# A change to a kernel

A Trainium2 kernel in raw Bass. Each change is traced through the code before it is run; then its result is given, and at the end why.

## The inputs

From the reference program:

~~~python
D_MODEL = 1024
BATCH = 1
SEQ = 256
DEPTH = 2
N_A_LAYERS = DEPTH // 2
N_B_LAYERS = DEPTH - N_A_LAYERS
EPS = 1e-6
HG_EXPAND = 128
HG_HEADS = D_MODEL // HG_EXPAND
HG_DK = D_MODEL // HG_HEADS
HG_DV = D_MODEL // HG_HEADS
HG_CHUNK = 64
DIL_GROUPS = ((128, 1), (512, 4), (2048, 16))
N_GROUPS = len(DIL_GROUPS)
HEAD_DIM = 128
KV_PER_GROUP = 2
Q_PER_KV = 2
Q_WIDTH = N_GROUPS * KV_PER_GROUP * Q_PER_KV * HEAD_DIM
KV_WIDTH = N_GROUPS * KV_PER_GROUP * HEAD_DIM
ATT_OUT_WIDTH = KV_PER_GROUP * Q_PER_KV * HEAD_DIM
ROT_DIM = HEAD_DIM // 4
ROPE_THETA = 500000.0
Q_BLOCK = 128
PEER_HEADS = 8
PEER_TOPK = 16
N_KEYS = 128
N_EXPERTS = N_KEYS * N_KEYS
PEER_DKEY = 256
PEER_CHUNK = 128
kernel_name = "yoco_hgrn2_dilated_attn_peer"
_drawn_inputs = setup_inputs
def setup_inputs(seed: int = 0) -> dict:
    key = jax.random.key(seed)
    ks = jax.random.split(key, 20)
    nrm = jax.random.normal
    D = D_MODEL
    return {
        "x": nrm(ks[0], (BATCH, SEQ, D), jnp.float32),
        "hgrn_norm": 1.0 + 0.02 * nrm(ks[1], (N_A_LAYERS, D), jnp.float32),
        "hgrn_w_in": nrm(ks[2], (N_A_LAYERS, D, 4 * D), jnp.float32) * D ** -0.5,
        "hgrn_lb_logits": 0.1 * nrm(ks[3], (N_A_LAYERS + 1, D), jnp.float32),
        "hgrn_out_norm": 1.0 + 0.02 * nrm(ks[4], (N_A_LAYERS, HG_DV), jnp.float32),
        "hgrn_w_out": nrm(ks[5], (N_A_LAYERS, D, D), jnp.float32) * D ** -0.5,
        "kv_norm": 1.0 + 0.02 * nrm(ks[6], (D,), jnp.float32),
        "w_kv": nrm(ks[7], (D, 2 * KV_WIDTH), jnp.float32) * D ** -0.5,
        "k_norm": 1.0 + 0.02 * nrm(ks[8], (HEAD_DIM,), jnp.float32),
        "attn_norm": 1.0 + 0.02 * nrm(ks[9], (N_B_LAYERS, D), jnp.float32),
        "w_q": nrm(ks[10], (N_B_LAYERS, D, Q_WIDTH), jnp.float32) * D ** -0.5,
        "q_norm": 1.0 + 0.02 * nrm(ks[11], (N_B_LAYERS, HEAD_DIM), jnp.float32),
        "w_o": nrm(ks[12], (N_B_LAYERS, ATT_OUT_WIDTH, D), jnp.float32) * ATT_OUT_WIDTH ** -0.5,
        "ffn_norm": 1.0 + 0.02 * nrm(ks[13], (DEPTH, D), jnp.float32),
        "peer_w_q": nrm(ks[14], (DEPTH, D, PEER_HEADS * PEER_DKEY), jnp.float32) * D ** -0.5,
        "peer_sub_keys": nrm(ks[15], (DEPTH, 2, N_KEYS, PEER_DKEY // 2), jnp.float32) * (PEER_DKEY // 2) ** -0.5,
        "peer_u": nrm(ks[16], (DEPTH, N_EXPERTS, D), jnp.float32) * D ** -0.5,
        "peer_v": nrm(ks[17], (DEPTH, N_EXPERTS, D), jnp.float32) * PEER_HEADS ** -0.5,
    }
def setup_inputs(seed=0):
    import zlib
    import numpy as np
    out = dict(_drawn_inputs(seed))
    spreads = {}
    factors = {'kv_norm': 5.058, 'k_norm': 6.104, 'attn_norm': 7.297, 'q_norm': 6.089}
    for name, (base, spread) in spreads.items():
        noise = np.random.default_rng([zlib.crc32(name.encode()), seed]).standard_normal(out[name].shape)
        drawn = base * np.exp(spread * noise) if base else spread * noise
        out[name] = __import__('jax').numpy.asarray(drawn.astype(out[name].dtype))
    for name, factor in factors.items():
        out[name] = (out[name] * factor).astype(out[name].dtype)
    return out
~~~

## The kernel

This version passes the check below. Parts that the changes do not touch are left out, as marked.

~~~python
import concourse.bass as bass
from concourse import mybir
from contextlib import ExitStack
F32 = mybir.dt.float32
U32 = mybir.dt.uint32
U8 = mybir.dt.uint8
ALU = mybir.AluOpType
ACT = mybir.ActivationFunctionType
AX = mybir.AxisListType
P = 128
D = 1024
KT_D = D // P
TILES = 2
EPS = 1e-6
HG_HEADS = D // P
# ... lines 16 to 24 left out
TOPK = 16
PART = 2
PARTS = ((0, 1), (1, 1), (2, 2), (4, 2), (6, 2))
N_KEYS = 128
N_EXPERTS = N_KEYS * N_KEYS
PHASES = 4
RING = 8
# ... lines 32 to 47 stand in the diff
LAYER_ROWS = ((*range(W_IN, W_KV), *range(W_P0, W_P1)), (*range(W_KV, W_P0), *range(W_P1, W_END)))
LENT, AHEAD = 7, 3
LENT_FIRST = W_KV
# ... lines 51 to 53 left out
    for layer, t in ((0, 0), (0, 1), (1, 0), (1, 1)):
# ... lines 55 to 68 left out
CHUNKS, HOMES, RINGED, KEPT = place_chunks()
GAIN_ROWS = 5
ROW_HG, ROW_KV, ROW_ATT, ROW_F0, ROW_F1 = range(GAIN_ROWS)
GAIN_HG = GAIN_KV = 0
GAIN_F0 = GAIN_F1 = 1
# ... lines 74 to 80 left out
class Chain:
    def __init__(self, engine, sem):
        self.engine, self.sem, self.n, self.base, self.step = engine, sem, 0, 0, None
    def tick(self, ins):
        self.n += 1
        ins.then_inc(self.sem, 1)
    def link(self, ins):
        self.tick(ins)
        self.engine.wait_ge(self.sem, self.base + self.n if self.step is None else self.step + (self.base + self.n))
# ... lines 90 to 94 left out
def later_half(a, level):
    return a.rearrange("p (b s w) -> p b s w", s=2, w=P >> level)[:, :, 1, :]
class Count:
# ... lines 98 to 103 stand in the diff
        self.met = {}
# ... lines 105 to 107 left out
def build(nc, x_d, wall_d, gains_d, lb_d, headg_d, rope_d, amask_d, lmask_d, ident_d, iota_d, skt_d,
          u_d, v_d, out_d):
    ctx = ExitStack()
    with ctx:
        def sb(name, shape, dt=F32):
            return ctx.enter_context(nc.sbuf_tensor(name, shape, dt))
        def sem(name):
            return ctx.enter_context(nc.semaphore(name))
        u_ring = sb("u_ring", [P, RING, D])
        v_ring = sb("v_ring", [P, RING, D])
        lent = [ring[:, 2 * n:2 * n + 2, :].rearrange("p r d -> p (r d)") for ring in (u_ring, v_ring)
                for n in range(RING // 2)][0:LENT]
# ... lines 120 to 126 stand in the diff
        headg = sb("headg", [P, 3, HD])
        lbl = sb("lbl", [P, 2, HG_HEADS])
        lb_a = sb("lb_a", [P, HG_HEADS])
# ... lines 130 to 136 stand in the diff
        idx_all = sb("idx_all", [P, PHASES * SLOTS], U32)
        gate_all = sb("gate_all", [P, PHASES * SLOTS])
# ... lines 139 to 141 left out
        qT, kT, bT, eT, qe, ke, gi, raw, on, sT, vi, state = (part(n * D, D) for n in range(12))
# ... lines 143 to 160 left out
        xr = sb("xr", [P, TILES])
# ... lines 162 to 168 left out
        ci = sb("ci", [P, PART, TOPK], U32)
        ab = sb("ab", [P, PART, 2, TOPK], U32)
# ... lines 171 to 184 stand in the diff
        bank = [pb("bank0", 512), pb("bank1", 512)]
        tr = pb("tr", D)
        scp = pb("scp", D)
# ... lines 188 to 192 left out
        w_in = [sem(f"w_in{r}") for r in range(WRING)]
# ... lines 194 to 199 left out
        bank_read = sem("bank_read")
        u_in = [sem(f"u_in{r}") for r in range(RING)]
        v_in = [sem(f"v_in{r}") for r in range(RING)]
        u_used = sem("u_used")
        v_used = sem("v_used")
        idx_ready = sem("idx_ready")
        zi_ready = sem("zi_ready")
        ez_ready = sem("ez_ready")
# ... lines 208 to 214 stand in the diff
        act_side = sem("act_side")
# ... lines 216 to 223 left out
        pair_read = sem("pair_read")
# ... lines 225 to 227 left out
        pv_done = sem("pv_done")
# ... lines 229 to 246 stand in the diff
                yield from route(phase)
            parts = {}
# ... lines 249 to 265 left out
        def _(sp):
# ... lines 267 to 273 stand in the diff
                src = wall_d[CHUNKS[n]]
                kind, at = HOMES[n]
                if kind == "ring":
                    if at >= WRING:
                        sp.wait_ge(w_used, WRING + RINGED[at - WRING] + 1)
                    sp.dma_start(w_ring[:, at % WRING, :], src).then_inc(w_in[at % WRING], 16)
                elif kind == "lent":
                    sp.dma_start(lent[at], src).then_inc(lent_in[2 * at // RING], 16)
                elif kind == "ahead":
                    sp.dma_start(ahead[at], src).then_inc(ahead_in, 16)
                elif n in KEPT[0::2]:
                    if n > KEPT[0]:
                        sp.wait_ge(w_used, WRING + KEPT[1] + 1)
                    sp.dma_start(kept[:, :], src).then_inc(kept_in, 16)
# ... lines 288 to 291 left out
            for dst, src in ((on, lmask_d), (headg[:, :, :], headg_d), gain(GAIN_F0, ROW_F0), (skt[:, :, :, :], skt_d),
                             (iota[:, :], iota_d), (h[:, 1, :], x_d[1]), gain(GAIN_ATT, ROW_ATT)):
                sp.dma_start(dst, src).then_inc(later_in, 16)
# ... lines 295 to 298 left out
            at = LENT_FIRST + RING
# ... lines 300 to 302 left out
            sp.wait_ge(mixed, TILES)
            for dst, src in ((amask, amask_d), gain(GAIN_KV, ROW_KV), (rope[:, :, :, :], rope_d)):
                sp.dma_start(dst, src).then_inc(late_in, 16)
            for t in range(TILES):
                stream(at, W_P0 - W_KV)
                at += W_P0 - W_KV
                if t == 0:
                    sp.wait_ge(acc_read, 1)
                    dst, src = gain(GAIN_F1, ROW_F1)
                    sp.dma_start(dst, src).then_inc(gain_in, 16)
# ... lines 313 to 315 left out
            sp.wait_ge(acc_read, PHASES - 1)
            sp.dma_start(out_d[0], h[:, 0, :]).then_inc(stored, 16)
            for c in range(2):
                s = slice(c * 512, (c + 1) * 512)
                sp.wait_ge(acc_read, PHASES + c)
# ... lines 321 to 323 left out
        def _(pool):
            nc.gpsimd.memset(qe, 0.0).then_inc(cleared, 1)
            nc.gpsimd.memset(sT, 0.0).then_inc(cleared, 1)
            pool.sem_inc(u_used, RING)
            pool.sem_inc(v_used, 1 + RING)
            def fetch(ring, table, arrived, n, r):
                slot = n * RING + r
                chunk = r // 2 + (RING // 2 if ring is v_ring else 0)
                if n == 0 and chunk < LENT:
# ... lines 333 to 342 stand in the diff
            for n in range(PHASES * ROUNDS):
                if n % GROUPS == 0:
                    pool.wait_ge(idx_ready, n // GROUPS + 1)
# ... lines 346 to 350 left out
        def _(dve):
# ... lines 352 to 354 left out
            link, tick = chain.link, chain.tick
            count = Count()
            def tt(out, a, b, op):
                return V.tensor_tensor(out, a, b, op)
            def wait_next(sem, n=1):
                dve.wait_ge(sem, count.next(sem.name, n))
# ... lines 361 to 394 left out
            def pair_is_read():
                dve.sem_inc(pair_read, 1)
# ... lines 397 to 410 left out
            def hgrn(t):
                token_rsqrt(t)
                if t == 0:
                    dve.wait_ge(consts_in, 16 * EARLY)
# ... lines 415 to 422 stand in the diff
                wait_next(projected)
# ... lines 424 to 453 left out
                for level in range(LEVELS + 1):
                    if level < LEVELS:
# ... lines 456 to 458 left out
                        link(decay(level + 1, 0, k_dst, kT))
                        dve.sem_inc(operands, 1)
# ... lines 461 to 466 stand in the diff
                    count.pairs += 1
                    if level:
# ... lines 469 to 482 left out
                def gates(c):
                    s = slice(c * 512, (c + 1) * 512)
# ... lines 485 to 490 stand in the diff
                    b3 = heads_of(bT)
                    link(tt(heads_of(eT), b3[:, :, P - 1:P].to_broadcast([P, HG_HEADS, P]), b3, ALU.subtract))
# ... lines 493 to 515 left out
                count.pairs += 1
                if t == 0:
# ... lines 518 to 524 stand in the diff
                cos, sin = (rope[:, t, m:m + 1, :].to_broadcast([P, n, HALF_ROT]) for m in range(2))
                tick(tt(rp[:, 0, 0:n, :], x1, cos, ALU.mult))
# ... lines 527 to 536 left out
            def attention(t):
                if t == 0:
                    dve.wait_ge(late_in, 16 * LATE)
                dve.wait_ge(acc_read, t + 1)
# ... lines 541 to 566 stand in the diff
                        link(V.reciprocal(rt[:, j:j + 1], den[:, j - 1:j]))
# ... lines 568 to 579 left out
                dve.sem_inc(bank_read, 1)
# ... lines 581 to 587 stand in the diff
                        (link if op is ops[-1] and m is of[-1] else tick)(op(m))
            def key_part(p):
                lo, heads = PARTS[p]
                if p < 3:
                    wait_next(projected)
                pairs = [(n, a) for n in range(heads) for a in range(2)]
                sc = lambda m: s_all[:, lo + m[0], m[1], :]
                first = lambda a, m: a[:, m[0], m[1], 0:8]
                last = lambda a, m: a[:, m[0], m[1], 8:16]
# ... lines 597 to 605 left out
            def pair_part(phase, p):
                layer, t = PHASE_OF[phase]
                lo, heads = PARTS[p]
                dve.wait_ge(transposed, count.normed)
                hot_n = hot[:, 0:2 * heads * TOPK, :]
                each([lambda n: V.max(cs[:, n, 0:8], cand[:, n, :])], range(heads))
# ... lines 612 to 619 stand in the diff
                tick(V.tensor_scalar(ab[:, 0:heads, 0, :], ci[:, 0:heads, :], 4, None, ALU.logical_shift_right))
                link(V.tensor_scalar(ab[:, 0:heads, 1, :], ci[:, 0:heads, :], TOPK - 1, None, ALU.bitwise_and))
                link(V.tensor_copy(abf[:, 0:heads, :, :], ab[:, 0:heads, :, :]))
                link(tt(hot_n, over(abf[:, 0:heads, :, :].rearrange("p n a k -> p (n a k)"), TOPK),
                        iota[:, :].unsqueeze(1).to_broadcast([P, 2 * heads * TOPK, TOPK]), ALU.is_equal))
                h4 = hot_n.rearrange("p (m k) n -> p m k n", k=TOPK)
# ... lines 626 to 646 stand in the diff
                    dve.wait_ge(gain_in, 16)
                for first, width, of, _ in PIECES[layer]:
                    s = slice(first, first + width)
                    count.chunks += of
                    dve.wait_ge(w_used, WRING + count.chunks)
                    hc = h[:, t, s]
# ... lines 653 to 659 stand in the diff
                dve.sem_inc(mixed, 1)
                token_rsqrt(t)
                link(V.tensor_copy(xr[:, t:t + 1], rs[:, 0:1]))
# ... lines 663 to 689 stand in the diff
                return (attention if layer else hgrn)(t)
            def gather(phase, lo, hi):
                layer, t = PHASE_OF[phase]
                first = phase * ROUNDS + lo
                def round_of(i, n):
# ... lines 695 to 704 stand in the diff
                    gate = (first + n) * RING
                    gate = gate_all[:, gate:gate + RING] if i is None else gate_all[:, bass.ds(i * (GROUPS * RING) + gate, RING)]
# ... lines 707 to 709 left out
                    rows.link(tt(zi[:, c], zi[:, c], z[:, c], ALU.mult))
                    dve.sem_inc(zi_ready, 1)
# ... lines 712 to 725 stand in the diff
                        for n in range(GROUPS):
                            round_of(i, n)
                    rows.leave((hi - lo) // GROUPS)
                else:
# ... lines 730 to 749 stand in the diff
            dve.wait_ge(x_in, 16)
            run(gather, mixer, route)
        @block.scalar
        def _(act):
            A = nc.scalar
            chain = Chain(act, act_side)
            link, tick = chain.link, chain.tick
            count = Count()
            def wait_next(sem, n=1):
                act.wait_ge(sem, count.next(sem.name, n))
# ... lines 760 to 772 left out
            def take_bank(chunks, *moves):
                count.chunks += chunks
                act.wait_ge(w_used, WRING + count.chunks)
                source = bank[count.banks % 2]
# ... lines 777 to 779 left out
                act.sem_inc(bank_read, 1)
# ... lines 781 to 835 left out
            def attention(t):
# ... lines 837 to 846 left out
                tokens = slice(t * P, (t + 1) * P)
# ... lines 848 to 866 left out
                count.banks += 1
                take_transposes((xT[:, 0:4, :].rearrange("p n t -> p (n t)"), tr[:, 0:512]))
# ... lines 869 to 882 stand in the diff
                def queries(c):
                    take_bank(2, (qpT[layer][:, 4 * c:4 * c + 4, :].rearrange("p n t -> p (n t)"), 0, 512, ACT.Copy, 1.0))
                def scores(c):
# ... lines 886 to 889 left out
                    act.sem_inc(bank_read, 1)
                    count.banks += 1
                def head(n):
# ... lines 893 to 897 left out
                    act.sem_inc(bank_read, 1)
                    count.banks += 1
                    act.sem_inc(projected, 1)
                for first, width, _, at in PIECES[layer]:
                    take_transposes((xT[:, first // P:(first + width) // P, :].rearrange("p n t -> p (n t)"),
                                     tr[:, at:at + width]))
# ... lines 904 to 916 stand in the diff
                yield rest(phase)
            def mixer(phase):
                layer, t = PHASE_OF[phase]
                return (attention if layer else hgrn)(t)
            def gather(phase, lo, hi):
                first = phase * ROUNDS + lo
                def round_of(i, n):
# ... lines 924 to 929 stand in the diff
                        tick(A.activation(h[:, earlier, 0:512], acc[:, 0:512], ACT.Copy))
                        link(A.activation(h[:, earlier, 512:D], acc[:, 512:D], ACT.Copy))
                        act.sem_inc(acc_read, 1)
# ... lines 933 to 941 stand in the diff
                        for n in range(GROUPS):
# ... lines 943 to 950 left out
        def _(pe):
            M = nc.tensor.matmul
            count = Count()
            def wait_next(sem, n=1):
                pe.wait_ge(sem, count.next(sem.name, n))
            def transpose(blocks):
                if count.transposes:
                    pe.wait_ge(transposes_read, count.transposes)
# ... lines 959 to 965 stand in the diff
                wait_next(to_transpose)
                transpose(blocks)
            def transpose_part(blocks, n, at):
                wait_next(to_transpose)
                pe.wait_ge(transposes_read, count.transposes - min(n, 1))
# ... lines 971 to 986 stand in the diff
                kind, at = HOMES[n]
                if kind == "ring":
                    pe.wait_ge(w_in[at % WRING], 16 * (at // WRING + 1))
                    return w_ring[:, at % WRING, :]
                if kind == "lent":
                    pe.wait_ge(lent_in[2 * at // RING], 16 * LENT_OF[2 * at // RING])
# ... lines 993 to 996 left out
                pe.wait_ge(kept_in, 16 * (at + 1))
# ... lines 998 to 1003 left out
            def lent_read(chunks):
                pe.wait_ge(w_used, WRING + LENT_FIRST + chunks)
# ... lines 1006 to 1024 left out
            def hgrn(t):
                def scores(level):
                    wait_next(operands)
                    if count.pairs >= 2:
                        pe.wait_ge(pair_read, count.pairs - 1)
# ... lines 1030 to 1059 left out
                pe.wait_ge(pair_read, count.pairs)
# ... lines 1061 to 1070 left out
                if t == 0:
                    wait_next(to_transpose)
# ... lines 1073 to 1079 stand in the diff
                for c in range(2):
                    transpose_part(width(on)[4 * c:4 * c + 4], c, c * 512)
# ... lines 1082 to 1098 left out
            def attention(t):
# ... lines 1100 to 1115 left out
                def score(j):
                    pe.wait_ge(pair_read, count.pairs)
# ... lines 1118 to 1145 left out
                yield
# ... lines 1147 to 1163 stand in the diff
                    turn_of[c] = count.banks
                def scores(c):
                    out = take_turn()
                    pe.wait_ge(bank_read, turn_of[c])
# ... lines 1168 to 1171 left out
                def head(n):
# ... lines 1173 to 1186 left out
                    pe.wait_ge(bank_read, turn)
# ... lines 1188 to 1190 left out
                head(0)
# ... lines 1192 to 1204 stand in the diff
                return (attention if layer else hgrn)(t)
            level_buffers = ((qe, ke), (xn[:, :], raw))
            def gather(phase, lo, hi):
# ... lines 1208 to 1231 stand in the diff
                            round_of(i, n)
                else:
# ... lines 1234 to 1248 stand in the diff
    import numpy as np
# ... lines 1250 to 1260 left out
    gains = np.stack([get["hgrn_norm"][0], get["kv_norm"], get["attn_norm"][0], get["ffn_norm"][0], get["ffn_norm"][1]])
    headg = np.ascontiguousarray(np.broadcast_to(
        np.stack([get["hgrn_out_norm"][0], get["k_norm"], get["q_norm"][0]])[None], (P, 3, HD)))
    lbl = get["hgrn_lb_logits"].reshape(2, HG_HEADS, P).transpose(2, 0, 1)
    skt = get["peer_sub_keys"].transpose(3, 0, 1, 2)
    tokens = TILES * P
# ... lines 1267 to 1278 left out
    for level in range(1, LEVELS + 1):
        w = P >> level
        level_masks.append((i // (2 * w) == j // (2 * w)) & ((i // w) % 2 == 1) & ((j // w) % 2 == 0))
    lmask = np.stack(level_masks, 1).astype(np.float32).reshape(P, -1)
    iota = np.ascontiguousarray(np.broadcast_to(np.arange(TOPK, dtype=np.float32), (P, TOPK)))
    nc = bacc.Bacc("TRN2", target_bir_lowering=False, num_devices=1)
# ... lines 1285 to 1291 stand in the diff
        args.append(nc.dram_tensor(f"in_{name}", a.shape, mb.dt.from_np(a.dtype), kind="ExternalInput").ap())
    args.append(nc.dram_tensor("out_0", (TILES, P, D), mb.dt.float32, kind="ExternalOutput").ap())
# ... lines 1294 to 1296 left out
~~~

## The check

Each version is built for the chip and then run in the instruction-level simulator with its race detector on. The run must end, and the outputs must be finite and agree with the reference within bounds. A version can fail by a data race, a semaphore race, a deadlock, NaN or inf, wrong values, a read of memory that it has not written, or a refusal by the build. The simulator fills memory that was never written with NaN and refuses most reads of bytes that still belong to an earlier tile.

## Change 1, to the kernel above

~~~diff
--- before.py
+++ after.py
@@ -32,16 +32,15 @@
 GROUPS = TOPK // RING
 ROUNDS = HEADS * GROUPS
 SLOTS = HEADS * TOPK
-WRING = 4
+WRING = 3
 CHUNK = 2048
-LAST_ROWS = 5
-VECTOR_ROUNDS, VECTOR_ROWS = (*range(12, 16), *range(28, 32), *range(44, 48)), 2
+PACK = 4
+TOK = P // PACK
 GELU_CUBE = 0.044715
 GELU_SCALE = 0.7978845608028654
 LOWEST = -3.0e38
 EARLY, LATER, LATE = 3, 7, 3
 ROW_LINKS = 4
-PSUM_ROUNDS = 6
 PIECES = (((0, 512, 2, 0), (512, 256, 1, 512), (768, 256, 1, 0)), ((0, 512, 1, 0), (512, 512, 1, 512)))
 RSQRT_SEED = float(0x5F3759DF)
 W_IN, W_OUT, W_KV, W_Q, W_O, W_P0, W_P1, W_END = 0, 16, 20, 26, 32, 34, 42, 50
@@ -98,6 +97,8 @@
     def __init__(self):
         self.chunks = 0
         self.banks = 0
+        self.parts = 0
+        self.alone = -1
         self.transposes = 0
         self.normed = 0
         self.pairs = 0
@@ -120,7 +121,8 @@
         kept = sb("kept", [P, CHUNK])
         w_ring = sb("w_ring", [P, WRING, CHUNK])
         h = sb("h", [P, TILES, D])
-        xp = sb("xp", [P, TILES, D])
+        xp = sb("xp", [P, D])
+        xrep = sb("xrep", [P, PACK, D])
         xn = sb("xn", [P, D])
         xT = sb("xT", [P, KT_D, P])
         gains = sb("gains", [P, 3, D])
@@ -130,7 +132,8 @@
         lb_b = sb("lb_b", [P, HG_HEADS])
         rope = sb("rope", [P, TILES, 2, HALF_ROT])
         lmask = sb("lmask", [P, LEVELS + 1, P], U8)
-        ident = sb("ident", [P, P])
+        consts = sb("consts", [P, P + TOK])
+        ident, stack = consts[:, 0:P], consts[:, P:P + TOK]
         iota = sb("iota", [P, TOPK])
         ones = sb("ones", [P, P])
         skt = sb("skt", [P, 2, 2, N_KEYS])
@@ -171,14 +174,14 @@
         abf = sb("abf", [P, PART, 2, TOPK])
         hot = xn[:, :].rearrange("p (m n) -> p m n", n=TOPK)
         ef = sb("ef", [P, PART, 2, TOPK])
-        en = sb("en", [P, PART, TOPK])
+        flat = sb("flat", [P, 2, PART * TOPK])
         gsum = sb("gsum", [P, PART])
         z = sb("z", [P, TOPK])
         zi = sb("zi", [P, TOPK])
         ez = sb("ez", [P, TOPK])
         gz = sb("gz", [P, TOPK])
         act_w = sb("act_w", [P, TOPK])
-        diag = sb("diag", [P, RING, P])
+        diag = sb("diag", [P, RING, TOK])
         def pb(name, width):
             return ctx.enter_context(nc.psum_tensor(name, [P, width], F32))
         acc = pb("acc", D)
@@ -208,7 +211,6 @@
         act_ready = sem("act_ready")
         diag_ready = sem("diag_ready")
         acc_done = sem("acc_done")
-        row_added = sem("row_added")
         acc_read = sem("acc_read")
         dve_rows = sem("dve_rows")
         dve_side = sem("dve_side")
@@ -229,18 +231,17 @@
         scored = sem("scored")
         cleared = sem("cleared")
         factor_ready = sem("factor_ready")
+        slots_ready = sem("slots_ready")
+        slots_turned = sem("slots_turned")
+        xn_ready = sem("xn_ready")
+        rep_full = sem("rep_full")
+        rep_read = sem("rep_read")
         mixed = sem("mixed")
         stored = sem("stored")
         PHASE_OF = [(0, 0), (0, 1), (1, 0), (1, 1)]
         block = ctx.enter_context(nc.Block())
-        def by_vector(n):
-            return VECTOR_ROWS * sum(m < n for m in VECTOR_ROUNDS)
-        def first_for_pe(n):
-            return VECTOR_ROWS if n in VECTOR_ROUNDS else 0
-        def worked_by_pe(n, r):
-            return n * RING + r + 1 - by_vector(n) - first_for_pe(n)
-        def rows_for_pe(phase, n):
-            return RING - LAST_ROWS if phase == PHASES - 1 and n == ROUNDS - 1 else RING
+        def by_token(a, c):
+            return a[c * TOK:(c + 1) * TOK]
         def run(rows_of, mixer, route):
             def side(phase):
                 yield from mixer(phase)
@@ -267,7 +268,7 @@
             def gain(n, row):
                 return gains[:, n, :], gains_d[row:row + 1, :].to_broadcast([P, D])
             sp.dma_start(h[:, 0, :], x_d[0]).then_inc(x_in, 16)
-            for dst, src in (gain(GAIN_HG, ROW_HG), (ident[:, :], ident_d), (lbl[:, :, :], lb_d)):
+            for dst, src in (gain(GAIN_HG, ROW_HG), (consts[:, :], ident_d), (lbl[:, :, :], lb_d)):
                 sp.dma_start(dst, src).then_inc(consts_in, 16)
             sp.sem_inc(w_used, WRING)
             def load(n):
@@ -333,10 +334,8 @@
                     pool.wait_ge(lent_free, chunk + 1)
                 if ring is u_ring:
                     pool.wait_ge(u_used, slot + 1)
-                elif n - 1 in VECTOR_ROUNDS and r < VECTOR_ROWS:
-                    pool.wait_ge(row_added, by_vector(n - 1) + r + 1)
                 else:
-                    pool.wait_ge(v_used, slot + 2 - by_vector(n))
+                    pool.wait_ge(v_used, slot + 2)
                 nc.gpsimd.indirect_dma_start(
                     out=ring[:, r, :], out_offset=None, in_=table,
                     in_offset=bass.IndirectOffsetOnAxis(ap=idx_all[:, slot:slot + 1], axis=0)).then_inc(arrived[r], 16)
@@ -415,8 +414,11 @@
                 scale_gain(t, GAIN_HG, xn[:, :], rs[:, 0:1])
                 if t == 0:
                     lower_bound()
-                yield
-                yield
+                count.banks += 1
+                yield
+                count.banks += 2
+                yield
+                count.banks += 2
                 if t == 0:
                     dve.wait_ge(later_in, 16 * LATER)
                     link(V.tensor_copy(lmask[:, :, :].rearrange("p l t -> p (l t)"), on))
@@ -461,6 +463,7 @@
                         if level + 2 <= LEVELS:
                             exponents(level + 2)
                     if level % 2 == 0:
+                        count.banks += 1 if level < 4 else 0
                         yield
                     from_pe()
                     pair = (scp, tr)[count.pairs % 2]
@@ -485,6 +488,7 @@
                     gate_by(gi[:, s], on[:, s])
                     g3 = heads_of(gi[:, s], HG_HEADS // 2)
                     link(tt(g3, g3, headg[:, 0:1, :].to_broadcast([P, HG_HEADS // 2, HD]), ALU.mult))
+                count.banks += 1
                 wait_next(projected, 2)
                 gates(0)
                 if t == 0:
@@ -518,7 +522,6 @@
                     dve.sem_inc(arena_free, 1)
                 yield
                 count.chunks += 16
-                count.banks += 8
             def rotate(x, n, t):
                 x3 = heads_of(x, n)
                 x1, x2 = x3[:, :, 0:HALF_ROT], x3[:, :, HALF_ROT:2 * HALF_ROT]
@@ -541,26 +544,31 @@
                 token_rsqrt(t)
                 link(V.tensor_copy(hr[:, :], rs[:, 0:1]))
                 scale_gain(t, GAIN_KV, xn[:, :], hr[:, :])
-                yield
+                count.banks += 1
+                yield
+                count.banks += 2
                 yield
                 dve.wait_ge(transposed, count.transposes)
                 scale_gain(t, GAIN_ATT, xn[:, :], hr[:, :])
+                count.banks += 1
                 yield
                 wait_next(projected)
                 norm_heads(ks, NKH, 1)
                 rotate(ks, NKH, t)
                 dve.sem_inc(to_transpose, 1)
                 count.transposes += 1
+                count.banks += 2
                 yield
                 wait_next(projected)
                 norm_heads(qs, NQH, 2)
                 rotate(qs, NQH, t)
                 dve.sem_inc(to_transpose, 1)
                 count.transposes += 2
+                count.banks += 1
                 yield
                 nk = P * (t + 1)
                 mask = amask[:, 0:3 * P] if t == 0 else amask[:, 3 * P:9 * P]
-                o = bank[(count.banks + 6) % 2]
+                o = bank[(count.banks - 1) % 2]
                 for j in range(NJH + 1):
                     if j > 0:
                         wait_next(pv_done)
@@ -581,7 +589,6 @@
                 dve.sem_inc(to_transpose, 1)
                 yield
                 count.chunks += 12
-                count.banks += 7
             def each(ops, of):
                 for op in ops:
                     for m in of:
@@ -612,8 +619,8 @@
                 each([lambda n: V.max_index(ci[:, n, 0:8], cs[:, n, 0:8], cand[:, n, :]),
                       lambda n: V.match_replace(cand[:, n, :], cs[:, n, 0:8], cand[:, n, :], LOWEST)], range(heads))
                 each([lambda n: V.max(cs[:, n, 8:16], cand[:, n, :])], range(heads))
-                g3 = gate_all[:, phase * SLOTS + lo * TOPK:phase * SLOTS + (lo + heads) * TOPK]\
-                    .rearrange("p (n k) -> p n k", n=heads)
+                m = heads * TOPK
+                g3 = flat[:, 1, 0:m].rearrange("p (n k) -> p n k", n=heads)
                 tick(tt(g3, cs[:, 0:heads, :], cs[:, 0:heads, 0:1].to_broadcast([P, heads, TOPK]), ALU.subtract))
                 each([lambda n: V.max_index(ci[:, n, 8:16], cs[:, n, 8:16], cand[:, n, :])], range(heads))
                 ask()
@@ -626,21 +633,24 @@
                 link(tt(h4, h4, tif[:, 0:heads, :, :].rearrange("p n a k -> p (n a) k").unsqueeze(2)
                         .to_broadcast([P, 2 * heads, TOPK, TOPK]), ALU.mult))
                 link(V.tensor_reduce(ef[:, 0:heads, :, :].rearrange("p n a k -> p (n a k)"), hot_n, AX.X, ALU.add))
-                link(V.scalar_tensor_tensor(out=en[:, 0:heads, :], in0=ef[:, 0:heads, 0, :], scalar=float(N_KEYS),
-                                            in1=ef[:, 0:heads, 1, :],
+                link(V.scalar_tensor_tensor(out=flat[:, 0, 0:m].rearrange("p (n k) -> p n k", n=heads), in0=ef[:, 0:heads, 0, :],
+                                            scalar=float(N_KEYS), in1=ef[:, 0:heads, 1, :],
                                             op0=ALU.mult, op1=ALU.add))
-                V.tensor_scalar(idx_all[:, phase * SLOTS + lo * TOPK:phase * SLOTS + (lo + heads) * TOPK],
-                                en[:, 0:heads, :].rearrange("p n k -> p (n k)"), float(layer * N_EXPERTS), None, ALU.add)\
-                    .then_inc(idx_ready, heads)
-            def gate_part(phase, p):
-                lo, heads = PARTS[p]
-                g3 = gate_all[:, phase * SLOTS + lo * TOPK:phase * SLOTS + (lo + heads) * TOPK]\
-                    .rearrange("p (n k) -> p n k", n=heads)
+                tick(V.tensor_scalar(flat[:, 0, 0:m], flat[:, 0, 0:m], float(layer * N_EXPERTS), None, ALU.add))
                 answer()
                 link(V.tensor_reduce(gsum[:, 0:heads], g3, AX.X, ALU.add))
                 link(V.reciprocal(gsum[:, 0:heads], gsum[:, 0:heads]))
                 link(V.scalar_tensor_tensor(out=g3, in0=g3, scalar=0.5, in1=over(gsum[:, 0:heads], TOPK), op0=ALU.mult,
                                             op1=ALU.mult))
+                dve.sem_inc(slots_ready, 1)
+                count.parts += 1
+                turned = bank[count.banks % 2]
+                count.banks += 1
+                dve.wait_ge(slots_turned, count.parts)
+                first = phase * SLOTS + lo * TOPK
+                V.tensor_copy(idx_all[:, first:first + m], turned[:, 0:m]).then_inc(idx_ready, heads)
+                link(V.tensor_copy(gate_all[:, first:first + m], turned[:, m:2 * m]))
+                dve.sem_inc(bank_read, 1)
             def route(phase):
                 layer, t = PHASE_OF[phase]
                 if phase == TILES:
@@ -653,7 +663,7 @@
                     link(tt(hc, hc, bank[count.banks % 2][:, 0:width], ALU.add))
                     dve.sem_inc(bank_read, 1)
                     count.banks += 1
-                    link(tt(xp[:, t, s], hc, gains[:, (GAIN_F0, GAIN_F1)[layer], s], ALU.mult))
+                    link(tt(xp[:, s], hc, gains[:, (GAIN_F0, GAIN_F1)[layer], s], ALU.mult))
                     count.transposes += 1
                     dve.sem_inc(to_transpose, 1)
                 count.normed = count.transposes
@@ -663,27 +673,23 @@
                 dve.sem_inc(factor_ready, 1)
                 yield
                 dve.wait_ge(transposed, count.normed)
-                for c in range(2):
-                    s = slice(c * 512, (c + 1) * 512)
-                    (link if c else tick)(V.tensor_scalar(scp[:, s], xp[:, t, s], xr[:, t:t + 1], None, ALU.mult))
-                if phase + 1 < PHASES:
-                    link(V.tensor_scalar(xp[:, t, :], xp[:, t, :], xr[:, t:t + 1], None, ALU.mult))
+                link(V.tensor_scalar(xp[:, :], xp[:, :], xr[:, t:t + 1], None, ALU.mult))
+                dve.sem_inc(xn_ready, 1)
                 count.chunks += 8
-                count.banks += 10
+                count.banks += 5
                 key_part(0)
                 pair_part(phase, 0)
-                yield
-                gate_part(phase, 0)
+                count.banks += 3
+                yield
                 key_part(1)
                 pair_part(phase, 1)
+                count.banks += 2
                 yield rest(phase)
             def rest(phase):
-                gate_part(phase, 1)
                 for p in range(2, len(PARTS)):
                     key_part(p)
                     yield
                     pair_part(phase, p)
-                    gate_part(phase, p)
                     yield
             def mixer(phase):
                 layer, t = PHASE_OF[phase]
@@ -695,10 +701,11 @@
                     at = lambda per, value: value if i is None else i * (GROUPS * per) + value
                     g = (lo + n) % GROUPS
                     c = slice(g * RING, (g + 1) * RING)
-                    tokens = scp[:, :] if phase + 1 == PHASES or lo + n < PSUM_ROUNDS else xp[:, t, :]
                     for r in range(RING):
+                        if lo + n == 0 and r < PACK:
+                            dve.wait_ge(rep_read, PACK * phase + r + 1)
                         dve.wait_ge(u_in[r], at(16, 16 * (first + n + 1)))
-                        V.scalar_tensor_tensor(out=u_ring[:, r, :], in0=u_ring[:, r, :], scalar=1.0, in1=tokens,
+                        V.scalar_tensor_tensor(out=u_ring[:, r, :], in0=u_ring[:, r, :], scalar=1.0, in1=xrep[:, r % PACK, :],
                                                op0=ALU.mult, op1=ALU.mult,
                                                accum_out=z[:, g * RING + r:g * RING + r + 1]).then_inc(u_used, 1)
                     dve.wait_ge(u_used, at(RING, RING + (first + n + 1) * RING))
@@ -712,14 +719,6 @@
                     dve.wait_ge(ez_ready, at(1, first + n + 1))
                     V.scalar_tensor_tensor(out=act_w[:, c], in0=ez[:, c], scalar=1.0, in1=gz[:, c], op0=ALU.add,
                                            op1=ALU.mult).then_inc(act_ready, 1)
-                    for r in range(first_for_pe(first + n)):
-                        at_row = by_vector(first + n) + r
-                        dve.wait_ge(act_ready, first + n + 1)
-                        dve.wait_ge(v_in[r], 16 * (first + n + 1))
-                        if at_row:
-                            dve.wait_ge(row_added, at_row)
-                        V.scalar_tensor_tensor(out=h[:, t, :], in0=v_ring[:, r, :], scalar=act_w[:, g * RING + r:g * RING + r + 1],
-                                               in1=h[:, t, :], op0=ALU.mult, op1=ALU.add).then_inc(row_added, 1)
                 if hi - lo > GROUPS:
                     with dve.Fori(0, (hi - lo) // GROUPS) as i:
                         rows.enter(i, ROW_LINKS * GROUPS)
@@ -730,20 +729,10 @@
                     for n in range(hi - lo):
                         round_of(None, n)
                 if hi == ROUNDS and phase + 1 == PHASES:
-                    r0 = RING - LAST_ROWS
-                    last = v_ring[:, r0, :]
-                    weight = lambda r: act_w[:, TOPK - RING + r:TOPK - RING + r + 1]
-                    dve.wait_ge(act_ready, PHASES * ROUNDS)
-                    dve.wait_ge(v_in[r0], 16 * PHASES * ROUNDS)
-                    link(V.tensor_scalar(last, last, weight(r0), None, ALU.mult))
-                    for r in range(r0 + 1, RING):
-                        dve.wait_ge(v_in[r], 16 * PHASES * ROUNDS)
-                        link(V.scalar_tensor_tensor(out=last, in0=v_ring[:, r, :], scalar=weight(r), in1=last,
-                                                    op0=ALU.mult, op1=ALU.add))
                     dve.wait_ge(acc_done, phase + 1)
                     for c in range(2):
                         s = slice(c * 512, (c + 1) * 512)
-                        link(tt(h[:, t, s], acc[:, s], last[:, s], ALU.add))
+                        link(V.tensor_copy(h[:, t, s], acc[:, s]))
                         dve.sem_inc(acc_read, 1)
             level_buffers = ((qe, ke), (xn[:, :], raw))
             link(V.memset(ones[:, :], 1.0))
@@ -869,14 +858,14 @@
                 count.chunks += 2
                 count.banks += 2
                 yield
-            def route_part(phase, p):
-                lo, heads = PARTS[p]
-                g = gate_all[:, phase * SLOTS + lo * TOPK:phase * SLOTS + (lo + heads) * TOPK]
+            def route_part(p):
+                g = flat[:, 1, 0:PARTS[p][1] * TOPK]
                 give(g, g, ACT.Exp)
             def rest(phase):
                 for p in range(2, len(PARTS)):
                     yield
-                    route_part(phase, p)
+                    route_part(p)
+                    count.banks += 1
                     yield
             def route(phase):
                 layer, t = PHASE_OF[phase]
@@ -904,13 +893,15 @@
                 head(0)
                 head(1)
                 yield
-                route_part(phase, 0)
+                route_part(0)
                 queries(1)
+                count.banks += 1
                 queries(2)
                 scores(1)
                 scores(2)
                 yield
-                route_part(phase, 1)
+                route_part(1)
+                count.banks += 1
                 queries(3)
                 scores(3)
                 act.sem_inc(projected, 1)
@@ -924,6 +915,12 @@
                     at = lambda per, value: value if i is None else i * (GROUPS * per) + value
                     g = (lo + n) % GROUPS
                     c = slice(g * RING, (g + 1) * RING)
+                    if lo + n == 0:
+                        act.wait_ge(u_used, RING + SLOTS * phase)
+                        for m in range(PACK):
+                            act.wait_ge(rep_full, PACK * phase + m + 1)
+                            source = (scp, tr)[m % 2]
+                            A.activation(xrep[:, m, :], source[:, :], ACT.Copy).then_inc(rep_read, 1)
                     if phase and lo + n == 0:
                         earlier = PHASE_OF[phase - 1][1]
                         act.wait_ge(acc_done, phase)
@@ -933,9 +930,9 @@
                     act.wait_ge(zi_ready, at(1, first + n + 1))
                     A.activation(ez[:, c], zi[:, c], ACT.Tanh, scale=GELU_SCALE).then_inc(ez_ready, 1)
                     act.wait_ge(act_ready, at(1, first + n + 1))
-                    for r in range(first_for_pe(first + n), rows_for_pe(phase, lo + n)):
-                        act.wait_ge(v_used, at(RING, (first + n) * RING + r + 2 - by_vector(first + n)))
-                        A.activation(diag[:, r, :], ident[:, :], ACT.Copy,
+                    for r in range(RING):
+                        act.wait_ge(v_used, at(RING, (first + n) * RING + r + 2))
+                        A.activation(diag[:, r, :], stack, ACT.Copy,
                                      scale=act_w[:, g * RING + r:g * RING + r + 1]).then_inc(diag_ready, 1)
                 if hi - lo > GROUPS:
                     with act.Fori(0, (hi - lo) // GROUPS) as i:
@@ -959,7 +956,7 @@
                 if count.pairs:
                     pe.wait_ge(pair_read, count.pairs)
                 for n, src in enumerate(blocks):
-                    ins = nc.tensor.transpose(tr[:, n * P:(n + 1) * P], src, ident[:, :])
+                    ins = nc.tensor.transpose(tr[:, n * P:(n + 1) * P], src, ident)
                 ins.then_inc(transposed, 1)
                 count.transposes += 1
             def transpose_new(blocks):
@@ -971,16 +968,36 @@
                 if n == 0:
                     pe.wait_ge(pair_read, count.pairs)
                 for m, src in enumerate(blocks):
-                    ins = nc.tensor.transpose(tr[:, at + m * P:at + (m + 1) * P], src, ident[:, :])
+                    ins = nc.tensor.transpose(tr[:, at + m * P:at + (m + 1) * P], src, ident)
                 ins.then_inc(transposed, 1)
                 count.transposes += 1
             def width(a):
                 return [a[:, n * P:(n + 1) * P] for n in range(KT_D)]
             def take_turn():
                 if count.banks >= 2:
-                    pe.wait_ge(bank_read, count.banks - 1)
+                    pe.wait_ge(bank_read, count.banks - (0 if count.alone == count.banks else 1))
                 count.banks += 1
                 return bank[(count.banks - 1) % 2]
+            def turn_slots(p):
+                m = 2 * PARTS[p][1] * TOPK // PACK
+                pe.wait_ge(bank_read, count.banks)
+                out = take_turn()
+                count.alone = count.banks
+                wait_next(slots_ready)
+                heads = PARTS[p][1]
+                x = flat[:, :, 0:heads * TOPK].rearrange("p a (q s) -> p a q s", s=PACK)
+                y = out[:, 0:PACK * m].rearrange("p (a q c) -> p a q c", a=2, c=PACK)
+                for c in range(PACK):
+                    for s in range(PACK):
+                        ins = M(by_token(y, s)[:, :, :, c], by_column(ident, c), x[:, :, :, s], start=True, stop=True)
+                ins.then_inc(slots_turned, 1)
+            def by_column(a, c):
+                return a[:, c * TOK:(c + 1) * TOK]
+            def replicate(m):
+                for s in (slice(0, 512), slice(512, D)):
+                    for g in range(PACK):
+                        ins = M(by_token((scp, tr)[m % 2], g)[:, s], by_column(ident, m), xp[:, s], start=True, stop=True)
+                ins.then_inc(rep_full, 1)
             def next_chunk():
                 n = count.chunks
                 count.chunks += 1
@@ -1073,7 +1090,7 @@
                     pe.wait_ge(transposes_read, count.transposes)
                     pe.wait_ge(pair_read, count.pairs - 1)
                     for n in range(HG_HEADS):
-                        ins = nc.tensor.transpose(tr[:, n * P:(n + 1) * P], ke[:, n * P:(n + 1) * P], ident[:, :])
+                        ins = nc.tensor.transpose(tr[:, n * P:(n + 1) * P], ke[:, n * P:(n + 1) * P], ident)
                     ins.then_inc(transposed, 1)
                     count.transposes += 1
                 yield
@@ -1147,17 +1164,18 @@
             def transpose_probs(blocks):
                 pe.wait_ge(transposes_read, count.transposes)
                 for n, src in enumerate(blocks):
-                    ins = nc.tensor.transpose(tr[:, n * P:(n + 1) * P], src, ident[:, :])
+                    ins = nc.tensor.transpose(tr[:, n * P:(n + 1) * P], src, ident)
                 ins.then_inc(transposed, 1)
                 count.transposes += 1
             def rest(phase):
                 for p in range(2, len(PARTS)):
                     yield
+                    turn_slots(p)
                     yield
             def route(phase):
                 layer, t = PHASE_OF[phase]
                 for n, (first, width, _, at) in enumerate(PIECES[layer]):
-                    transpose_part([xp[:, t, c:c + P] for c in range(first, first + width, P)], n, at)
+                    transpose_part([xp[:, c:c + P] for c in range(first, first + width, P)], n, at)
                 turn_of = {}
                 def queries(c):
                     project(1, True)
@@ -1192,13 +1210,20 @@
                 head(1)
                 yield
                 queries(1)
+                turn_slots(0)
                 queries(2)
                 scores(1)
                 scores(2)
                 yield
+                turn_slots(1)
                 queries(3)
                 scores(3)
                 count.next(projected.name, 3)
+                pe.wait_ge(xn_ready, phase + 1)
+                pe.wait_ge(transposes_read, count.transposes)
+                pe.wait_ge(pair_read, count.pairs)
+                replicate(0)
+                replicate(1)
                 yield rest(phase)
             def mixer(phase):
                 layer, t = PHASE_OF[phase]
@@ -1208,24 +1233,30 @@
                 layer, t = PHASE_OF[phase]
                 first = phase * ROUNDS + lo
                 halves = [slice(0, 512), slice(512, D)]
-                h_last = any(phase * ROUNDS <= n < (phase + 1) * ROUNDS for n in VECTOR_ROUNDS)
                 def round_of(i, n):
                     at = lambda per, value: value if i is None else i * (GROUPS * per) + value
-                    count_of = rows_for_pe(phase, lo + n)
-                    for r in range(first_for_pe(first + n), count_of):
-                        pe.wait_ge(diag_ready, at(RING, worked_by_pe(first + n, r)))
-                        pe.wait_ge(v_in[r], at(16, 16 * (first + n + 1)))
-                        for s in halves:
-                            ins = M(acc[:, s], diag[:, r, :], v_ring[:, r, s], start=h_last and lo + n == 0 and r == 0,
-                                    stop=not h_last and hi == ROUNDS and n == hi - lo - 1 and r == count_of - 1)
-                        ins.then_inc(v_used, 1)
+                    last = hi == ROUNDS and n == hi - lo - 1
+                    for q in range(0, RING, PACK):
+                        for half, s in enumerate(halves):
+                            for r in range(q, q + PACK):
+                                if half == 0:
+                                    pe.wait_ge(diag_ready, at(RING, (first + n) * RING + r + 1))
+                                    pe.wait_ge(v_in[r], at(16, 16 * (first + n + 1)))
+                                ins = M(by_token(acc, r % PACK)[:, s], diag[:, r, :], v_ring[:, r, s], start=False,
+                                        stop=last and q + PACK == RING)
+                                if half == 1:
+                                    ins.then_inc(v_used, 1)
                 if lo == 0:
                     pe.wait_ge(mixed, phase + 1)
                     pe.wait_ge(state_read, 1)
                     if phase:
                         pe.wait_ge(acc_read, phase)
-                    for s in halves if not h_last else ():
-                        M(acc[:, s], ident[:, :], h[:, t, s], start=True, stop=False)
+                    for s in halves:
+                        M(acc[:, s], ident, h[:, t, s], start=True, stop=False)
+                    for m in range(2, PACK):
+                        pe.wait_ge(rep_read, PACK * phase + m - 1)
+                        replicate(m)
+                    pe.wait_ge(rep_read, PACK * (phase + 1))
                 if hi - lo > GROUPS:
                     with pe.Fori(0, (hi - lo) // GROUPS) as i:
                         for n in range(GROUPS):
@@ -1234,15 +1265,8 @@
                     for n in range(hi - lo):
                         round_of(None, n)
                 if hi == ROUNDS:
-                    pe.wait_ge(v_used, 1 + RING + SLOTS * (phase + 1) - (RING - rows_for_pe(phase, ROUNDS - 1))
-                               - by_vector(ROUNDS * (phase + 1)))
-                    if h_last:
-                        pe.wait_ge(row_added, by_vector(ROUNDS * (phase + 1)))
-                        for s in halves:
-                            ins = M(acc[:, s], ident[:, :], h[:, t, s], start=False, stop=True)
-                        ins.then_inc(acc_done, 1)
-                    else:
-                        pe.sem_inc(acc_done, 1)
+                    pe.wait_ge(v_used, 1 + RING + SLOTS * (phase + 1))
+                    pe.sem_inc(acc_done, 1)
             pe.wait_ge(consts_in, 16 * EARLY)
             run(gather, mixer, route)
 def kernel(**inputs):
@@ -1285,7 +1309,7 @@
     arrays, args = {}, []
     for name, a in dict(
             x=get["x"].reshape(TILES, P, D), wall=wall, gains=gains, lb=lbl, headg=headg, rope=rope, amask=amask,
-            lmask=lmask, ident=np.eye(P, dtype=np.float32), iota=iota, skt=skt,
+            lmask=lmask, ident=np.concatenate([np.eye(P, dtype=np.float32), np.tile(np.eye(TOK, dtype=np.float32), (PACK, 1))], 1), iota=iota, skt=skt,
             u=get["peer_u"].reshape(-1, D), v=get["peer_v"].reshape(-1, D)).items():
         a = np.ascontiguousarray(a)
         arrays[f"in_{name}"] = a
~~~

### Trace

1. Hunks in order.
- Constants: `WRING` 4 to 3; `PACK = 4`, `TOK = 32`; the vector rounds and last rows go.
- `Count` gains `parts`, `alone`.
- SBUF: `xp` halves, `xrep [P,4,D]` is new, `consts` holds `ident` and `stack`, `flat` replaces `en`, `diag` is 32 wide.
- Semaphores: `row_added` goes; `slots_ready`, `slots_turned`, `xn_ready`, `rep_full`, `rep_read` come.
- SP loads `consts`. Pool waits `v_used` at `slot + 2`.
- DVE: bank counts are spread over the yields; `flat` goes through a bank to `idx_all`/`gate_all`; `xp` is scaled in place; the dots read `xrep`; the vector rows and last-row sum go.
- ACT: Exp on `flat`; PSUM to `xrep` copies ahead of the acc copy; `diag` comes from `stack`.
- PE: `turn_slots`, `replicate`, packed accumulation into `acc`, `acc_done` by `sem_inc`.
- Host: `ident` gets four stacked 32 by 32 identities.

2. Does the packed layout agree across its users? `turn_slots` writes `y[s*32+j, a, q, c]` from `x[c*32+j, a, q, s]`. Column `q*4+c` on partition `s*32+j` is thus slot `q*4+s` of token `c*32+j`. `replicate(m)` puts token `m*32+j` on partition `g*32+j`, for each g. Ring row r uses `xrep[:, r % PACK]`, the same c. `stack[s*32+j, j] = 1`, so `diag[:, r, :]` folds four slots onto output j, and `by_token(acc, r % PACK)` is token group c. The layout agrees. For heads = 1 the output spans 32 columns: indices 0:16, gates 16:32, as `turned[:, 0:m]` and `turned[:, m:2*m]` read. Expert ids under 32768 are exact in fp32.

3. Do the start flags in `turn_slots` harm one another? All 16 matmuls use `start=True` in one bank. The Trainium skill's PSUM page says this clears bits, never data, and nothing accumulates there. For `acc`, the `ident` matmul with `start=True` covers 128 partitions and 512 columns, so bits are set in all quadrants and the later `start=False` writes add. Output starts are 0/32/64/96, with K = 128 and M = 32: legal. Every bank user in the pack has a full-height row tile.

4. Bank counts. hgrn: 1+2+2, two from levels 0 and 2, then 1, which is 8, the removed constant. attention: 1+2+1+2+1 = 7; `o` uses start+7-1, the old start+6. route: 5, then a turn, 3, then a turn, 2; the non-turn ones total the old 10. PE does queries(1), `turn_slots(0)`, queries(2), scores(1), scores(2), `turn_slots(1)`, queries(3), scores(3): 3 between the turns and 2 after. ACT adds one after queries(1) and one before queries(3). After a turn, `alone == banks` makes the next `take_turn` wait for every read, DVE's included.

5. Can the slot turn stall? DVE answers the Exp, increments `slots_ready` and waits `slots_turned`. PE waits `bank_read` for queries(1), which ACT performs after `route_part(0)`, whose request DVE has already made. No loop there.

6. `v_used` with base 9: for global round N, row r, the previous use ends at 9 + (N-1)*8 + r+1 = 8N+r+2. ACT waits `(first + n) * RING + r + 2`, Pool `slot + 2`, equal at N=1, r=0 (10) and at N=63, r=7 (513). The PE end wait is 1+8+128*(phase+1), all rows done: 137 for phase 0 and 521 for phase 3. `diag_ready` is 8N+r+1, plain. `diag` is one instruction per row, each awaited.

7. SBUF growth: -8192 (`w_ring`), -4096 (`xp`), +16384 (`xrep`), +128 (`consts`), +128 (`flat` over `en`), -3072 (`diag`) = +1280 bytes per partition. The total cannot be formed from the printed lines.

8. Phase 0 start of gather. PE in route waits `xn_ready` 1, the transposes and pairs, then runs `replicate(0)` and `replicate(1)`: `rep_full` 2. In gather `lo == 0`, phase 0 has no `acc_read` wait; h goes to `acc`, then m=2 waits `rep_read` 1 and m=3 waits 2. ACT waits `u_used` 8, given by Pool, then `rep_full` 1, 2, 3, 4 with copies between. PE ends on `rep_read` 4. DVE waits 1..4 before its first four rows. Phase 0 completes this exchange, and `xp`, `scp` and `tr` are free when it ends.

9. Phase 1, same place: is the order across PE and ACT still consistent? ACT, first round, in its queue order:
- `act.wait_ge(u_used, RING + SLOTS * phase)`: 136, reached after phase 0's dots.
- `act.wait_ge(rep_full, PACK * phase + m + 1)`: 5, 6, 7, 8, a copy and `rep_read` increment after each.
- Only then `act.wait_ge(acc_done, phase)`, the copies of `acc` to `h`, and `act.sem_inc(acc_read, 1)`.

PE, same phase, in its order:
- route: `replicate(0)`, `replicate(1)`, `rep_full` 6.
- gather: `mixed` 2, `state_read`, then `if phase: pe.wait_ge(acc_read, phase)`, needing 1.
- The h matmuls, then `replicate(2)`, which would bring `rep_full` to 7.

ACT copies m=0 and m=1 and stops at `rep_full >= 7`. PE stops at `acc_read >= 1`. Each increment sits behind the other's wait.

10. Could anything else raise `acc_read` to 1? The printed increments are ACT's, for phases 1 to 3, and DVE's two in `if hi == ROUNDS and phase + 1 == PHASES`. They total 5, exactly what SP's final `acc_read, PHASES + c` needs with c=1, and SP's `acc_read, 1` means phase 0's result is back in `h`. A spare early increment would break that meaning. Could `rep_full` reach 7 another way? Only `replicate` increments it: four per phase, two of them behind the `acc_read` wait. Neither block is in a side generator that `run` could interleave ahead: both are straight-line code in gather, at `lo == 0` on PE and `lo + n == 0` on ACT. Each queue passes its waits in program order.

11. The other engines do not help. DVE at phase 1 waits `rep_read` 7 at r=2, after 6 was reached. Pool stops when `u_used` stops. SP waits for weights and `acc_read`. The stop is whole.

12. Weighing: the layout, accumulation bits, bank counts and `v_used` arithmetic close, and no race appears in phase 0's printed lines. The `acc_read`/`rep_full` cycle at the start of phase 1 holds on every schedule and comes before any output is stored. The forecast is a deadlock, PE on `acc_read` 1 and ACT on `rep_full` 7. The lines left out of `run` and the space total are the remaining doubt.

Verdict before the run: it deadlocks (chance of passing: 3 in 100).

### Result

The version deadlocked.

~~~text
DeadlockException: Deadlock detected!
simulate(): machine quiescent with 44 timeline(s) still parked — deadlock:
  core 0 I-12123: parked on SemWait { wait: SyncWait { sync_type: semaphore, id: 140, ant_name: Some("acc_read"), wait_mode: sem_ge_imm, wait_value: Some(1), wait_reg: None }, receive_overhead_ns: 29 }
  core 0 I-1387: parked on SemWait { wait: SyncWait { sync_type: semaphore, id: 132, ant_name: Some("u_used"), wait_mode: sem_ge_imm, wait_value: Some(139), wait_reg: None }, receive_overhead_ns: 8 }
  core 0 I-172: parked on SemWait { wait: SyncWait { sync_type: semaphore, id: 114, ant_name: Some("w_used"), wait_mode: sem_ge_imm, wait_value: Some(60), wait_reg: None }, receive_overhead_ns: 0 }
[cut]
~~~

## Trying a fix

Step 9 found this fault. The first parked line is its `acc_read` 1 wait. `u_used` 139 is Pool asking for slot 138 when 8 + 128 + 2 dots are done, as in step 11. This repair raises `rep_full` to 8 without `acc_read`; `replicate` never touches `acc`, so only PE's order changes.

~~~diff
--- before.py
+++ after.py
@@ -1250,11 +1250,11 @@
                     pe.wait_ge(mixed, phase + 1)
                     pe.wait_ge(state_read, 1)
+                    for m in range(2, PACK):
+                        pe.wait_ge(rep_read, PACK * phase + m - 1)
+                        replicate(m)
                     if phase:
                         pe.wait_ge(acc_read, phase)
                     for s in halves:
                         M(acc[:, s], ident, h[:, t, s], start=True, stop=False)
-                    for m in range(2, PACK):
-                        pe.wait_ge(rep_read, PACK * phase + m - 1)
-                        replicate(m)
                     pe.wait_ge(rep_read, PACK * (phase + 1))
                 if hi - lo > GROUPS:
~~~

In phase 1, `replicate(2)` needs `rep_read` 5 and `replicate(3)` needs 6, both given by ACT copies whose `rep_full` 5 and 6 come from route. ACT then gets 7 and 8, meets `acc_done` 1 already given, and raises `acc_read`. The `acc` writes still follow that wait, and every semaphore count is unchanged. Phases 2 and 3 repeat the order. The main risk is a later fault that the early stop hid, in attention's bank turns or values. Chance of passing: 80 in 100.

The patched version passed the check.

The run confirms that ending the wait cycle is enough for the check; the patched version was not run on a chip. The patch cures the fault: all counts stay, but the `h` matmuls into `acc` now stand behind `replicate(3)` and its `rep_read` wait. Placing ACT's `acc` copies, with their `acc_done` wait, ahead of its `xrep` copies would also break the printed cycle (not run). The message names no engine, and SP and DVE also have waits that can ask for `acc_read` 1, so reading the first parked line as PE's rests on the printed order of the waits.

## Why change 1 failed

The rule comes from the code: each queue meets its waits in program order, so two queues stop for good when each one's increment stands behind a wait for the other's. Before the change ACT had only `act.wait_ge(acc_done, phase)` ahead of its `acc` copies, and PE had already given that increment at the end of the phase before. A chip would hang too (not run); the Trainium skill's page on debugging hangs lists unsatisfiable semaphore waits as a usual cause.

The trace in hindsight. The forecast was right. Step 9 decided it by listing both queues' waits in order, and step 10 excluded any other increment; its count of five `acc_read` increments recounts correctly. Step 11's stop of DVE at r=2 fits the printed 139. The growth of 1280 bytes and the `v_used` values 10, 513, 137 and 521 recount correctly. The failing run settles the doubt on space, since the build produced a program that ran, and the doubt that left-out lines of `run` might break the cycle. The failing run got through the slot turns of phase 0 but compared no outputs, so it tested steps 2 to 4 only in part; the patched version keeps those lines and passed with correct values, though no run tested any of them alone.

To carry over. When a new handshake between two engines is inserted beside an existing one, list both engines' waits and increments in program order for the first phase in which both handshakes are active, here phase 1, because phase 0 skips the `acc_read` wait.
